# A change to a kernel

A Trainium2 kernel in raw Bass. Each change is traced through the code before it is run; then its result is given, and at the end why.

## The inputs

From the reference program:

~~~python
D_MODEL = 1024
BATCH = 1
SEQ = 512
DEPTH = 2
CHUNK = 64
N_MIXERS = 3
DEEPNORM_ALPHA = (2 * DEPTH) ** 0.25
DEEPNORM_BETA = (8 * DEPTH) ** -0.25
LN_EPS = 1e-5
RMS_EPS = 1e-6
NEG_INF = -1e30
GLA_HEADS = 4
GLA_DK = D_MODEL // 2 // GLA_HEADS
GLA_DV = D_MODEL // GLA_HEADS
GLA_GATE_RANK = 16
GLA_TAU = 16.0
GLA_HK = GLA_HEADS * GLA_DK
GLA_HV = GLA_HEADS * GLA_DV
RPA_HEADS = 16
RPA_HEAD_DIM = D_MODEL // RPA_HEADS
RPA_LEFT_CHUNKS = 8
RPA_BAND = (RPA_LEFT_CHUNKS + 1) * CHUNK
RPA_MAX_REL = 128
MLA_HEADS = 8
MLA_NOPE = 128
MLA_ROPE = 64
MLA_V = 128
MLA_Q_RANK = 384
MLA_KV_RANK = 256
MLA_QK = MLA_NOPE + MLA_ROPE
ROPE_BASE = 10000.0
Q_BLOCK = 128
FFN_HIDDEN = -(-8 * D_MODEL // (3 * 256)) * 256
N_GLA = len(range(0, DEPTH, N_MIXERS))
N_RPA = len(range(1, DEPTH, N_MIXERS))
N_MLA = len(range(2, DEPTH, N_MIXERS))
kernel_name = "hybrid_gla_chunkrel_mla_deepnorm"
_drawn_inputs = setup_inputs
def setup_inputs(seed: int = 0) -> dict:
    key = jax.random.key(seed)
    ks = jax.random.split(key, 20)
    D = D_MODEL
    gla_cols = 2 * GLA_HK + 2 * GLA_HV + GLA_GATE_RANK
    mla_cols = MLA_Q_RANK + MLA_KV_RANK + MLA_ROPE
    return {
        "x": jax.random.normal(ks[0], (BATCH, SEQ, D), jnp.float32),
        "gla_w_in": _w(ks[1], (N_GLA, D, gla_cols), D),
        "gla_w_gate_up": _w(ks[2], (N_GLA, GLA_GATE_RANK, GLA_HK), GLA_GATE_RANK),
        "gla_b_gate": 0.1 * jax.random.normal(ks[3], (N_GLA, GLA_HK), jnp.float32),
        "gla_norm_g": 1.0 + 0.02 * jax.random.normal(ks[4], (N_GLA, GLA_HV), jnp.float32),
        "gla_w_out": _w(ks[5], (N_GLA, GLA_HV, D), GLA_HV, DEEPNORM_BETA),
        "rpa_w_in": _w(ks[6], (N_RPA, D, 3 * D), D),
        "rpa_rel_bias": 0.5 * jax.random.normal(ks[7], (N_RPA, RPA_HEADS, 2 * RPA_MAX_REL + 1), jnp.float32),
        "rpa_w_out": _w(ks[8], (N_RPA, D, D), D, DEEPNORM_BETA),
        "mla_w_in": _w(ks[9], (N_MLA, D, mla_cols), D),
        "mla_q_norm_g": 1.0 + 0.02 * jax.random.normal(ks[10], (N_MLA, MLA_Q_RANK), jnp.float32),
        "mla_kv_norm_g": 1.0 + 0.02 * jax.random.normal(ks[11], (N_MLA, MLA_KV_RANK), jnp.float32),
        "mla_w_uq": _w(ks[12], (N_MLA, MLA_Q_RANK, MLA_HEADS * MLA_QK), MLA_Q_RANK),
        "mla_w_ukv": _w(ks[13], (N_MLA, MLA_KV_RANK, MLA_HEADS * (MLA_NOPE + MLA_V)), MLA_KV_RANK),
        "mla_w_out": _w(ks[14], (N_MLA, MLA_HEADS * MLA_V, D), MLA_HEADS * MLA_V, DEEPNORM_BETA),
        "ffn_w_in": _w(ks[15], (DEPTH, D, 2 * FFN_HIDDEN), D),
        "ffn_w_out": _w(ks[16], (DEPTH, FFN_HIDDEN, D), FFN_HIDDEN, DEEPNORM_BETA),
        "ln_g": 1.0 + 0.02 * jax.random.normal(ks[17], (DEPTH, 2, D), jnp.float32),
        "ln_b": 0.02 * jax.random.normal(ks[18], (DEPTH, 2, D), jnp.float32),
    }
def setup_inputs(seed=0):
    import zlib
    import numpy as np
    out = dict(_drawn_inputs(seed))
    spreads = {}
    factors = {'gla_b_gate': 6.384, 'gla_norm_g': 8.0, 'rpa_rel_bias': 2.886}
    for name, (base, spread) in spreads.items():
        noise = np.random.default_rng([zlib.crc32(name.encode()), seed]).standard_normal(out[name].shape)
        drawn = base * np.exp(spread * noise) if base else spread * noise
        out[name] = __import__('jax').numpy.asarray(drawn.astype(out[name].dtype))
    for name, factor in factors.items():
        out[name] = (out[name] * factor).astype(out[name].dtype)
    return out
~~~

## The kernel

This version passes the check below. Parts that the changes do not touch are left out, as marked.

~~~python
from contextlib import ExitStack
import numpy as np
import concourse.bass as bass
from concourse import mybir
F32 = mybir.dt.float32
F32R = mybir.dt.float32r
I32 = mybir.dt.int32
ALU = mybir.AluOpType
ACT = mybir.ActivationFunctionType
AX = mybir.AxisListType
P = 128
D_MODEL = 1024
SEQ = 512
DEPTH = 2
CHUNK = 64
ALPHA = (2 * DEPTH) ** 0.25
LN_EPS = 1e-5
NEG_INF = -1e30
KD = D_MODEL // P
TILES = SEQ // P
HALF = 512
# ... lines 22 to 28 left out
GLA_HV = GLA_HEADS * GLA_DV
RPA_HEADS = 16
# ... lines 31 to 36 stand in the diff
RING = 4
RAWS = 2
GLA_V = 0
GLA_R = GLA_V + KD
GLA_QK = GLA_R + KD
GLA_OUT = GLA_QK + 2 * GLA_HEADS
# ... lines 43 to 50 stand in the diff
TAIL = 4
def build_program(nc, a):
    ctx = ExitStack()
    with ctx:
# ... lines 55 to 57 left out
        def sb(name, shape, dt=F32):
            size = 4
            for s in shape[1:]:
                size *= s
            at = place[0]
            place[0] += (size + 31) // 32 * 32
            return sb_at(name, shape, dt, at)
        def sem(name):
            return ctx.enter_context(nc.semaphore(name))
        raw = sb("raw", [P, RAWS, 2, SLAB])
        w_hi = sb("w_hi", [P, RING, SLAB], F32R)
        w_lo = sb("w_lo", [P, RING, SLAB], F32R)
        t_hi = sb("t_hi", [P, KD, SEQ], F32R)
        t_lo = sb("t_lo", [P, KD, SEQ], F32R)
# ... lines 72 to 79 left out
        gate_s = sb("gate_s", [P, 2, SEQ])
        prod_at = place[0]
# ... lines 82 to 89 stand in the diff
        mv = sb("mv", [P, TILES, 2])
        var_eps = sb("var_eps", [P, TILES])
        rstd = sb("rstd", [P, TILES])
# ... lines 93 to 100 left out
        UNITS = RPA_HEADS * TILES
        neg_max = sb("neg_max", [P, UNITS])
        row_sum = sb("row_sum", [P, UNITS])
        inv_sum = sb("inv_sum", [P, UNITS])
        def carve(start, end):
            at = [start]
            def get(name, shape, dt=F32):
                size = 4
                for s in shape[1:]:
                    size *= s
                t = sb_at(name, shape, dt, at[0])
                at[0] += size
                assert at[0] <= end, name
                return t
            return get, at
        get, at = carve(region, region_end)
# ... lines 117 to 128 left out
        get, _ = carve(rg_at, region_end)
# ... lines 130 to 132 left out
        get, _ = carve(on_at, region_end)
        x_t = get("x_t", [P, KD, SEQ])
        get, _ = carve(on_at, region_end)
        g_e = get("g_e", [P, GLA_HEADS, SEQ])
        g_c = get("g_c", [P, GLA_HEADS, SEQ])
        get, _ = carve(kt_at, region_end)
        g_low = get("g_low", [GLA_RANK, SEQ])
        w_up = get("w_up", [GLA_RANK, GLA_HK])
        norm_g = sb_at("norm_g", [P, D_MODEL], F32, gate_at)
        keep = sb_at("keep", [P, SEQ], F32, prod_at)
# ... lines 143 to 155 stand in the diff
        get, _ = carve(gb_at, region)
        r_p = get("r_p", [P, 4, SEQ])
        assert place[0] <= nc.sbuf_usable_end, (place[0], nc.sbuf_usable_end)
        bank = [ctx.enter_context(nc.psum_tensor(f"bank{i}", [P, HALF], F32)) for i in range(8)]
        raw_full = [sem(f"raw_full{i}") for i in range(RAWS)]
        first_full = sem("first_full")
        hi_done = sem("hi_done")
# ... lines 163 to 169 stand in the diff
        h_full = sem("h_full")
        small_full = sem("small_full")
# ... lines 172 to 210 left out
        o_stats = sem("o_stats")
        o_rstd = sem("o_rstd")
# ... lines 213 to 225 stand in the diff
        v_lo_done = sem("v_lo_done")
        p_scaled = sem("p_scaled")
# ... lines 228 to 231 left out
        o_copied = sem("o_copied")
        o_hi = sem("o_hi")
        o_lo = sem("o_lo")
# ... lines 235 to 237 left out
        LN_BANKS = [[(6, 7), (2, 3), (4, 5), (0, 1)], [(4, 5), (0, 1), (2, 3), (6, 7)],
                    [(0, 1), (2, 3), (4, 5), (6, 7)], [(4, 5), (6, 7), (0, 1), (2, 3)]]
# ... lines 240 to 245 stand in the diff
                return slice(t + 1, t + 1 + 5 * t + 1, 5)
            return slice(15 - 5 * t, 15 + t + 1, 6)
# ... lines 248 to 274 left out
        def _(act):
            def split_hi(n, i=None):
                if n >= SLABS:
                    return
                pair = n // 2
                more = 0 if i is None else i
                if n == 0:
                    act.wait_ge(first_full, 16)
                else:
                    act.wait_ge(raw_full[pair % RAWS], more * 16 + 16 * (pair // RAWS + 1))
                if n >= RING:
                    act.wait_ge(slab_done, more * RING + (n - RING + 1))
                nc.scalar.activation(w_hi[:, n % RING, :], raw[:, pair % RAWS, n % 2, :], ACT.Copy).then_inc(hi_done, 1)
# ... lines 288 to 309 left out
            def out_projection(n0, slabs, ln):
                banks = LN_BANKS[ln]
                for k in range(slabs - TAIL):
                    split_hi(n0 + k + RING)
                behind = n0 + slabs - TAIL + RING
                if ln == 3:
                    return
                turned_high(ln, 0, banks)
                split_hi(behind)
                split_hi(behind + 1)
                turned_high(ln, 1, banks)
                split_hi(behind + 2)
                split_hi(behind + 3)
                turned_high(ln, 2, banks)
                turned_high(ln, 3, banks)
            def feed_forward(f, n0):
                def body(i, first):
                    for c in range(2):
                        act.wait_ge(slab_done, i * RING + (n0 + 2 * c + 1))
# ... lines 329 to 334 left out
                        nc.scalar.activation(a_hi[:, bass.ds(i * 2 + c, 1), :], prod[:, bass.ds(c, 1), :],
                                             ACT.Copy).then_inc(a_hi_done[f], 1)
# ... lines 337 to 339 left out
            load_gb(0)
            for i in range(4):
# ... lines 342 to 349 stand in the diff
            token_major(0, GLA_V, lambda half, t: 4 * half + t, lambda half, t, b: nc.scalar.activation(
                g_v[:, t, half * HALF:(half + 1) * HALF], b[:, :], ACT.Copy))
            act.wait_ge(low_done, 1)
            nc.scalar.activation(g_low[:, :], bank[0][0:GLA_RANK, :], ACT.Copy).then_inc(low_out, 1)
# ... lines 354 to 357 left out
            nc.scalar.activation(g_e[:, :, :], g_e[:, :, :], ACT.Exp, scale=-1.0).then_inc(act_step, 1)
# ... lines 359 to 362 left out
            nc.scalar.activation(g_q[:, :, :], g_c[:, :, :], ACT.Exp, scale=1.0 / GLA_TAU).then_inc(exps_done, 1)
# ... lines 364 to 401 left out
                        turned_high(GLA_YT, done, GLA_Y_BANKS)
                normalise_o(t)
# ... lines 404 to 443 stand in the diff
                if hd >= 2 and t == 0:
                    act.wait_ge(pv_done, hd - 1)
                nc.scalar.activation(pt_hi[:, weight_blocks(s), :],
                                     bank[4 + s % 2][:, 0:(t + 1) * P].rearrange("p (j c) -> p j c", c=P),
                                     ACT.Copy).then_inc(p_hi, 1)
            def pair_high(p):
                if p == 0:
                    act.wait_ge(slab_done, RPA_OUT)
                act.wait_ge(o_copied, 2 * p + 2)
                nc.scalar.activation(t_hi[:, p, :], r_o[:, p, :], ACT.Copy).then_inc(o_hi, 1)
            def last_pair_high(hd):
                rows = slice(hd * RPA_D, (hd + 1) * RPA_D)
                act.wait_ge(pv_done, RPA_HEADS - 1 + hd)
                nc.scalar.activation(t_hi[rows, RPA_PAIRS - 1, :], bank[6 + hd][rows, :], ACT.Copy).then_inc(last_hi, 1)
            act.wait_ge(normed[1], TILES)
            for s in range(UNITS + 2):
                p, step, t = s // (2 * TILES), s % (2 * TILES), s % TILES
                if s < UNITS:
                    act.wait_ge(max_done, s + 1)
                    if s >= 4:
                        act.wait_ge(p_turned, s - 3)
                    nc.scalar.activation(r_p[:, s % 4, 0:(t + 1) * P], bank[2 + s % 2][:, 0:(t + 1) * P], ACT.Exp,
                                         bias=neg_max[:, s:s + 1], accum_out=row_sum[:, s:s + 1]).then_inc(exp_done, 1)
# ... lines 467 to 482 stand in the diff
            last_pair_high(1)
            out_projection(RPA_OUT, KD, 2)
# ... lines 485 to 488 left out
        def _(pool):
            steps = [0]
            def own(ins):
                steps[0] += 1
                ins.then_inc(pool_step, 1)
                pool.wait_ge(pool_step, steps[0])
            def split_lo(n, i=None):
                if n >= SLABS:
                    return
                more = 0 if i is None else i
                pair = n // 2
                pool.wait_ge(hi_done, more * RING + (n + 1))
                nc.gpsimd.tensor_tensor(w_lo[:, n % RING, :], raw[:, pair % RAWS, n % 2, :],
                                        w_hi[:, n % RING, :].bitcast(F32), ALU.subtract).then_inc(lo_done, 1)
# ... lines 503 to 506 left out
            def out_projection(n0, slabs, ln):
                for k in range(slabs - TAIL):
                    split_lo(n0 + k + RING)
                behind = n0 + slabs - TAIL + RING
                ln_rstd(ln, 0)
                ln_rstd(ln, 1)
                split_lo(behind)
                ln_rstd(ln, 2)
                split_lo(behind + 1)
                split_lo(behind + 2)
                ln_rstd(ln, 3)
                split_lo(behind + 3)
            def feed_forward(n0):
                with pool.Fori(0, KF // 2) as i:
# ... lines 521 to 538 stand in the diff
                split_lo(n)
            for n in range(GLA_V, GLA_R):
                split_lo(n + RING)
            for half in range(2):
                for k in range(KD // 2):
                    split_lo(GLA_R + half * (KD // 2) + k + RING)
                for t in range(TILES):
                    cols = slice(half * HALF, (half + 1) * HALF)
                    pool.wait_ge(tok_out[1], half * TILES + t + 1)
                    nc.gpsimd.tensor_tensor(g_rg[:, t, cols], g_rg[:, t, cols], norm_g[:, cols], ALU.mult).then_inc(rg_done, 1)
            for n in range(GLA_QK, GLA_OUT):
                split_lo(n + RING)
            for t in range(TILES):
                pool.wait_ge(o_stats, t + 1)
                own(nc.gpsimd.tensor_scalar(var_eps_o[:, t, :], mv_o[:, t, :, 1], LN_EPS, None, ALU.add))
                nc.gpsimd.tensor_tensor(rstd_o[:, t, :], var_eps_o[:, t, :], minus_half[:, :], ALU.pow).then_inc(o_rstd, 1)
            out_projection(GLA_OUT, KD, 0)
            feed_forward(FFN_IN[0])
            out_projection(FFN_OUT[0], KF, 1)
            for n in range(RPA_V, RPA_OUT):
                split_lo(n + RING)
            for p in range(RPA_PAIRS - 1):
                pool.wait_ge(o_hi, p + 1)
                nc.gpsimd.tensor_tensor(t_lo[:, p, :], r_o[:, p, :], t_hi[:, p, :].bitcast(F32), ALU.subtract).then_inc(o_lo, 1)
            out_projection(RPA_OUT, KD, 2)
            feed_forward(FFN_IN[1])
            out_projection(FFN_OUT[1], KF, 3)
        @block.vector
        def _(dve):
            steps = [0]
            def own(ins):
                steps[0] += 1
                ins.then_inc(dve_step, 1)
                dve.wait_ge(dve_step, steps[0])
# ... lines 573 to 580 left out
            def layer_norm(ln, n_end):
                banks = LN_BANKS[ln]
                def residual(t):
# ... lines 584 to 589 left out
                    for half in range(2):
                        cols = slice(half * HALF, (half + 1) * HALF)
# ... lines 592 to 594 left out
                    ins = nc.vector.bn_aggr(mv[:, t, :], bn[:, t, :])
# ... lines 596 to 635 left out
            for i in range(4):
                dve.wait_ge(x_hi, i + 1)
                nc.vector.tensor_tensor(t_lo[:, 2 * i:2 * i + 2, :], x_t[:, 2 * i:2 * i + 2, :],
                                        t_hi[:, 2 * i:2 * i + 2, :].bitcast(F32), ALU.subtract).then_inc(x_lo, 1)
            dve.wait_ge(wg_ready, 1)
            dve.wait_ge(zeroed, 2)
            nc.vector.tensor_tensor(wg_lo[:, :, 0:GLA_RANK], wg_raw[:, :, :], wg_hi[:, :, 0:GLA_RANK].bitcast(F32),
                                    ALU.subtract).then_inc(wg_ready, 1)
            for hd in range(GLA_HEADS):
                dve.wait_ge(abs_done, hd + 1)
                if hd == 0:
                    dve.wait_ge(x_lo, 4)
                nc.vector.tensor_scalar(g_c[:, hd, :], bank[hd][:, :], b_gate[:, hd:hd + 1], 0.0, ALU.add, ALU.min).then_inc(min_done, 1)
# ... lines 649 to 655 stand in the diff
            cum = g_c[:, :, :].rearrange("p h (c i) -> p (h c) i", i=CHUNK)
            nc.vector.tensor_tensor(g_e[:, :, :].rearrange("p h (c i) -> p (h c) i", i=CHUNK),
                                    cum[:, :, CHUNK - 1:CHUNK].to_broadcast([P, GLA_HEADS * CHUNKS, CHUNK]), cum,
                                    ALU.subtract).then_inc(rest_done, 1)
            dve.wait_ge(exps_done, 4)
            for hd in range(GLA_HEADS):
                b_q, b_k = bank[4 + 2 * (hd % 2)], bank[5 + 2 * (hd % 2)]
                dve.wait_ge(slab_done, GLA_QK + 2 * hd + 1)
                nc.vector.scalar_tensor_tensor(out=g_q[:, hd, :], in0=b_q[:, :], scalar=GLA_DK ** -0.5, in1=g_q[:, hd, :],
                                               op0=ALU.mult, op1=ALU.mult).then_inc(qk_scaled, 1)
                dve.wait_ge(slab_done, GLA_QK + 2 * hd + 2)
                nc.vector.tensor_tensor(g_ki[:, hd, :], b_k[:, :], g_ki[:, hd, :], ALU.mult).then_inc(qk_scaled, 1)
                nc.vector.tensor_tensor(g_ke[:, hd, :], b_k[:, :], g_ke[:, hd, :], ALU.mult).then_inc(qk_scaled, 1)
# ... lines 669 to 674 left out
            def update_state(c):
# ... lines 676 to 683 left out
                for hd in range(GLA_HEADS):
# ... lines 685 to 688 left out
                    else:
                        last = nc.vector.scalar_tensor_tensor(
                            out=new, in0=g_state[:, c % 2, hd, :], scalar=decay[:, hd * CHUNKS + c:hd * CHUNKS + c + 1],
# ... lines 692 to 698 stand in the diff
                    dve.wait_ge(rg_done, 2 * TILES)
                nc.vector.tensor_tensor(g_on[:, t, :], g_on[:, t, :], g_rg[:, t, :], ALU.mult).then_inc(y_done, 1)
            mask_scores(0)
            for t in range(TILES):
# ... lines 703 to 721 left out
                nc.vector.scalar_tensor_tensor(out=shift_o[:, t, :], in0=mv_o[:, t, :, 0], scalar=-1.0,
                                               in1=rstd_o[:, t, :], op0=ALU.mult, op1=ALU.mult).then_inc(shift_done, 1)
# ... lines 724 to 727 left out
            feed_forward(0, FFN_IN[0])
            layer_norm(1, RPA_V)
# ... lines 730 to 750 stand in the diff
                own(nc.vector.reciprocal(inv_sum[:, s:s + 1], row_sum[:, s:s + 1]))
                w = r_p[:, s % 4, 0:(t + 1) * P]
                nc.vector.tensor_scalar(w, w, inv_sum[:, s:s + 1], None, ALU.mult).then_inc(p_scaled, 1)
            def weights_low(s):
                t = s % TILES
                dve.wait_ge(p_hi, s + 1)
                nc.vector.tensor_tensor(pt_lo[:, weight_blocks(s), :],
                                        bank[4 + s % 2][:, 0:(t + 1) * P].rearrange("p (j c) -> p j c", c=P),
                                        pt_hi[:, weight_blocks(s), :].bitcast(F32), ALU.subtract).then_inc(p_lo, 1)
            def head_out(hd):
                p, rows = hd // 2, slice(hd % 2 * RPA_D, (hd % 2 + 1) * RPA_D)
                o = bank[6 + hd % 2][rows, :]
                if p < RPA_PAIRS - 1:
                    dve.wait_ge(pv_done, hd + 1)
                    nc.vector.tensor_copy(r_o[rows, p, :], o).then_inc(o_copied, 1)
                else:
                    dve.wait_ge(last_hi, hd % 2 + 1)
                    nc.vector.tensor_tensor(t_lo[rows, p, :], o, t_hi[rows, p, :].bitcast(F32), ALU.subtract).then_inc(o_copied, 1)
            for half in range(2):
                for t in range(TILES):
                    cols = slice(half * HALF, (half + 1) * HALF)
                    dve.wait_ge(tok_out[2], half * TILES + t + 1)
                    nc.vector.tensor_tensor(r_v_lo[:, t, cols], bank[RPA_V_BANKS[4 * half + t]][:, :],
# ... lines 774 to 801 stand in the diff
            head_out(RPA_HEADS - 1)
# ... lines 803 to 806 left out
        def _(pe):
            def three(out, l_hi, l_lo, r_hi, r_lo, start, stop, skip=False):
                nc.tensor.matmul(out, l_hi, r_hi, start=start, stop=False, skip_group_check=skip)
                nc.tensor.matmul(out, l_hi, r_lo, start=False, stop=False, skip_group_check=skip)
                return nc.tensor.matmul(out, l_lo, r_hi, start=False, stop=stop, skip_group_check=skip)
            def columns_piece(n, b, ks, toks=slice(0, SEQ)):
                s = n % RING
                for k in ks:
                    cols = slice(k * P, (k + 1) * P)
                    last = three(bank[b][:, toks], w_hi[:, s, cols], w_lo[:, s, cols], t_hi[:, k, toks], t_lo[:, k, toks],
                                 k == 0, k == KD - 1)
                return last
            def token_major(which, n0, bank_of, free=None, behind_ln=None):
                def part(half, kk, t):
                    n = n0 + half * (KD // 2) + kk
                    for j in range(2):
# ... lines 823 to 825 left out
                        toks = slice(t * P, (t + 1) * P)
                        cols = slice(j * HALF, (j + 1) * HALF)
# ... lines 828 to 832 left out
                for half in range(2):
                    groups = [(0, 1), (2, 3)] if half == 0 and behind_ln is not None else [(0, 1, 2, 3)]
                    for g, tiles in enumerate(groups):
                        for kk in range(KD // 2):
# ... lines 837 to 845 left out
                            if g == len(groups) - 1:
                                last.then_inc(slab_done, 1)
# ... lines 848 to 854 left out
                    last.then_inc(turned[which], 1)
# ... lines 856 to 870 stand in the diff
                        if g == 0:
# ... lines 872 to 877 stand in the diff
                        if g == len(groups) - 1:
                            last.then_inc(slab_done, 1)
                        else:
                            beside(k)
                for t in range(TILES):
                    for k in range(slabs - TAIL, slabs):
                        if t == 0:
                            pe.wait_ge(lo_done, n0 + k + 1)
                            ready(k)
                        last = part(k, t)
                        if t == TILES - 1:
                            last.then_inc(slab_done, 1)
                        if k == slabs - TAIL // 2 - 1 and t >= 2 and ln < 3:
                            turn_normed(ln, t - 2)
                    if t < TILES - 1:
                        last.then_inc(acc_done[ln], 1)
# ... lines 894 to 939 left out
            def ke_and_scores(t):
                toks = slice(t * P, (t + 1) * P)
# ... lines 942 to 948 left out
            def updates(c):
                t, rows = c // 2, slice((c % 2) * CHUNK, (c % 2 + 1) * CHUNK)
# ... lines 951 to 956 left out
            def inter(c):
                rows = slice((c % 2) * CHUNK, (c % 2 + 1) * CHUNK)
                for hd in range(GLA_HEADS):
                    last = nc.tensor.matmul(bank[hd // 2][rows, (hd % 2) * GLA_DV:(hd % 2 + 1) * GLA_DV],
                                            g_q[:, hd, c * CHUNK:(c + 1) * CHUNK], g_state[:, c % 2, hd, :],
                                            start=False, stop=True, skip_group_check=True)
                last.then_inc(inter_done, 1)
# ... lines 964 to 970 stand in the diff
            pe.wait_ge(tok_out[1], 2 * TILES)
# ... lines 972 to 1013 left out
            def ffn_out(f, ln):
# ... lines 1015 to 1018 left out
                        pe.wait_ge(prod_done[f], KF)
# ... lines 1020 to 1059 stand in the diff
                if s >= 2:
                    pe.wait_ge(p_lo, s - 1)
# ... lines 1062 to 1065 left out
            def weights_v(hd, js):
                p = hd // 2
                for j in js:
                    if j == 0:
                        pe.wait_ge(p_lo, TILES * (hd + 1))
                        if hd >= 2:
                            pe.wait_ge(o_copied, hd - 1)
                    blocks, cols = key_blocks(hd % 2, j), slice(p * P, (p + 1) * P)
                    last = three(bank[6 + hd % 2][:, j * P:SEQ], r_v_hi[:, j, cols], r_v_lo[:, j, cols],
# ... lines 1075 to 1083 stand in the diff
                if s < UNITS:
# ... lines 1085 to 1104 stand in the diff
                if t == 3:
                    pe.wait_ge(o_copied, RPA_HEADS)
            def rpa_beside(k):
                if k == 0:
# ... lines 1109 to 1115 stand in the diff
    m = w.shape[1] // P
    return w.reshape(KD, P, m, P).transpose(2, 1, 0, 3).reshape(m, P, SLAB)
def _rows(w):
    return w.reshape(-1, P, SLAB)
def _token_major(w):
    return w.reshape(KD // 2, 2, P, 2, HALF).transpose(3, 0, 2, 1, 4).reshape(KD, P, SLAB)
def _paired(x, y):
    return np.stack([x, y], axis=1).reshape(-1, P, SLAB)
def kernel(x, gla_w_in, gla_w_gate_up, gla_b_gate, gla_norm_g, gla_w_out,
# ... lines 1125 to 1133 left out
    r_in = np.asarray(rpa_w_in)[0]
    ffn_in, ffn_out = np.asarray(ffn_w_in), np.asarray(ffn_w_out)
    def ffn(i):
        return [_paired(_columns(ffn_in[i][:, :FFN]), _columns(ffn_in[i][:, FFN:])), _rows(ffn_out[i])]
    stream = np.concatenate(
        [_token_major(g_in[:, k_end:v_end]), _token_major(g_in[:, v_end:r_end]),
# ... lines 1140 to 1146 stand in the diff
    last = rel[:, 2 * RPA_MAX_REL:]
    arrays = {
        "stream": np.ascontiguousarray(stream.reshape(SLABS // 2, 2, P, SLAB).transpose(0, 2, 1, 3)),
        "x": np.ascontiguousarray(x2),
        "x_t": np.ascontiguousarray(x2.T.reshape(KD, P, SEQ).transpose(1, 0, 2)),
        "w_gate_down": np.ascontiguousarray(g_in[:, r_end:].reshape(KD, P, GLA_RANK).transpose(1, 0, 2)),
# ... lines 1153 to 1164 stand in the diff
    return r.results[0]["out"].reshape(1, SEQ, D_MODEL)
~~~

## The check

Each version is built for the chip and then run in the instruction-level simulator with its race detector on. The run must end, and the outputs must be finite and agree with the reference within bounds. A version can fail by a data race, a semaphore race, a deadlock, NaN or inf, wrong values, a read of memory that it has not written, or a refusal by the build. The simulator fills memory that was never written with NaN and refuses most reads of bytes that still belong to an earlier tile.

## Change 1, to the kernel above

~~~diff
--- before.py
+++ after.py
@@ -31,6 +31,7 @@
 RPA_D = D_MODEL // RPA_HEADS
 RPA_PAIRS = RPA_HEADS // 2
 RPA_MAX_REL = 128
+BIAS_ROW = 3 * P
 FFN = -(-8 * D_MODEL // (3 * 256)) * 256
 KF = FFN // P
 SLAB = 1024
@@ -43,8 +44,8 @@
 FFN_IN = [GLA_OUT + KD, 0]
 FFN_OUT = [FFN_IN[0] + 2 * KF, 0]
 RPA_V = FFN_OUT[0] + KF
-RPA_QK = RPA_V + KD
-RPA_OUT = RPA_QK + 2 * RPA_PAIRS
+RPA_KQ = RPA_V + KD
+RPA_OUT = RPA_KQ + 2 * RPA_PAIRS
 FFN_IN[1] = RPA_OUT + KD
 FFN_OUT[1] = FFN_IN[1] + 2 * KF
 SLABS = FFN_OUT[1] + KF
@@ -82,8 +83,6 @@
         prod = sb("prod", [P, 2, SEQ])
         prod_end = place[0]
         ident = sb("ident", [P, P])
-        flip = sb("flip", [P, P], F32R)
-        flip_f = sb("flip_f", [P, P])
         causal = sb("causal", [P, GLA_HEADS, P])
         minus_half = sb("minus_half", [P, GLA_HEADS])
         bn = sb("bn", [P, TILES, 12])
@@ -143,13 +142,10 @@
         get, _ = carve(region, prod_end)
         r_v_hi = get("r_v_hi", [P, TILES, D_MODEL], F32R)
         r_v_lo = get("r_v_lo", [P, TILES, D_MODEL], F32R)
-        r_q_hi = get("r_q_hi", [P, 2, SEQ], F32R)
-        r_q_lo = get("r_q_lo", [P, 2, SEQ], F32R)
-        r_k_hi = get("r_k_hi", [P, 2, SEQ], F32R)
-        r_k_lo = get("r_k_lo", [P, 2, SEQ], F32R)
-        b_raw = get("b_raw", [P, 2, 2, 2 * P])
-        b_hi = get("b_hi", [P, 2, 2, 2 * P], F32R)
-        b_lo = get("b_lo", [P, 2, 2, 2 * P], F32R)
+        r_q = get("r_q", [P, 2, 2, SEQ], F32R)
+        r_k_hi = get("r_k_hi", [P, 2, 2, SEQ], F32R)
+        r_k_lo = get("r_k_lo", [P, 2, 2, SEQ], F32R)
+        r_b = get("r_b", [P, 2, 2, 2 * P])
         pt_hi = get("pt_hi", [P, TILES * (TILES + 1), P], F32R)
         pt_lo = get("pt_lo", [P, TILES * (TILES + 1), P], F32R)
         r_o = get("r_o", [P, RPA_PAIRS - 1, SEQ])
@@ -163,7 +159,6 @@
         lo_done = sem("lo_done")
         slab_done = sem("slab_done")
         consts = sem("consts")
-        flip_done = sem("flip_done")
         x_full = [sem(f"x_full{i}") for i in range(4)]
         x_hi = sem("x_hi")
         x_lo = sem("x_lo")
@@ -213,13 +208,14 @@
         shift_done = sem("shift_done")
         o_out = sem("o_out")
         y_done = sem("y_done")
+        rows_full = sem("rows_full")
         far_full = sem("far_full")
         bias_full = [sem("bias_full0"), sem("bias_full1")]
-        bias_sub = sem("bias_sub")
-        bias_hi = sem("bias_hi")
-        bias_lo = sem("bias_lo")
-        rqk_hi = sem("rqk_hi")
-        rqk_lo = sem("rqk_lo")
+        s_biased = sem("s_biased")
+        k_hi_done = sem("k_hi_done")
+        k_lo_done = sem("k_lo_done")
+        q_hi_done = sem("q_hi_done")
+        q_lo_done = sem("q_lo_done")
         s_done = sem("s_done")
         max_done = sem("max_done")
         exp_done = sem("exp_done")
@@ -240,6 +236,10 @@
         GLA_Y_BANKS = [(4, 5), (2, 3), (4, 5), (0, 1)]
         GATE_BANKS, UP_BANKS = [(6, 7), (0, 1)], [(2, 3), (2, 3)]
         RPA_V_BANKS = [4, 5, 0, 1, 2, 3, 6, 7]
+        def own_half(hd):
+            return slice(hd * RPA_D, (hd + 1) * RPA_D)
+        def other_half(hd):
+            return own_half(1 - hd)
         def weight_blocks(s):
             hd, t = s // TILES % 2, s % TILES
             if hd == 0:
@@ -342,8 +342,6 @@
                 split_hi(i)
                 act.wait_ge(x_full[i], 16)
                 nc.scalar.activation(t_hi[:, 2 * i:2 * i + 2, :], x_t[:, 2 * i:2 * i + 2, :], ACT.Copy).then_inc(x_hi, 1)
-            act.wait_ge(consts, 8)
-            nc.scalar.activation(flip[:, :], flip_f[:, :], ACT.Copy).then_inc(flip_done, 1)
             act.wait_ge(small_full, 64)
             act.wait_ge(zeroed, 2)
             nc.scalar.activation(wg_hi[:, :, 0:GLA_RANK], wg_raw[:, :, :], ACT.Copy).then_inc(wg_ready, 1)
@@ -404,40 +402,40 @@
             turned_high(GLA_YT, TILES - 1, GLA_Y_BANKS)
             out_projection(GLA_OUT, KD, 0)
             load_gb(1)
+            act.dma_start(a["bias_rows"], bass.AP(a["rel_bias"].tensor, 0, [[BIAS_ROW, RPA_HEADS], [0, P], [1, BIAS_ROW]])
+                          ).then_inc(rows_full, 16)
             feed_forward(0, FFN_IN[0])
             out_projection(FFN_OUT[0], KF, 1)
             def load_bias(p):
                 if p >= 2:
-                    act.wait_ge(bias_hi, p - 1)
-                    act.wait_ge(bias_lo, p - 1)
+                    act.wait_ge(s_biased, 2 * TILES * (p - 1))
                 for hd in range(2):
-                    tab = a["rel_bias"]
-                    start = (2 * p + hd) * 3 * P
-                    act.dma_start(b_raw[:, p % 2, hd, :], bass.AP(tab.tensor, start, [[1, P], [1, 2 * P]])).then_inc(
-                        bias_full[p % 2], 16)
-            def bias_high(p):
-                act.wait_ge(bias_sub, p + 1)
+                    start = (2 * p + hd) * P * BIAS_ROW + P - 1
+                    act.dma_start(r_b[:, p % 2, hd, :], bass.AP(a["bias_rows"].tensor, start, [[BIAS_ROW - 1, P], [1, 2 * P]])
+                                  ).then_inc(bias_full[p % 2], 16)
+            def k_high(p):
+                act.wait_ge(slab_done, RPA_KQ + 2 * p + 1)
                 if p >= 2:
                     act.wait_ge(s_done, 2 * TILES * (p - 1))
-                nc.scalar.activation(b_hi[:, p % 2, :, :], b_raw[:, p % 2, :, :], ACT.Copy).then_inc(bias_hi, 1)
-            def rpa_high(p, is_k):
-                n = RPA_QK + 2 * p + is_k
-                act.wait_ge(slab_done, n + 1)
-                if p >= 2:
-                    act.wait_ge(s_done, 2 * TILES * (p - 1))
-                if is_k:
-                    nc.scalar.activation(r_k_hi[:, p % 2, :], bank[1][:, :], ACT.Copy).then_inc(rqk_hi, 1)
-                else:
-                    nc.scalar.activation(r_q_hi[:, p % 2, :], bank[0][:, :], ACT.Copy, scale=RPA_D ** -0.5).then_inc(rqk_hi, 1)
-                split_hi(n + RING)
+                for hd in range(2):
+                    rows = own_half(hd)
+                    for out_rows in (rows, other_half(hd)):
+                        nc.scalar.activation(r_k_hi[out_rows, p % 2, hd, :], bank[0][rows, :], ACT.Copy).then_inc(k_hi_done, 1)
+                split_hi(RPA_KQ + 2 * p + RING)
+            def q_high(p):
+                act.wait_ge(slab_done, RPA_KQ + 2 * p + 2)
+                for hd in range(2):
+                    rows = own_half(hd)
+                    nc.scalar.activation(r_q[rows, p % 2, hd, :], bank[1][rows, :], ACT.Copy, scale=RPA_D ** -0.5).then_inc(q_hi_done, 1)
+                split_hi(RPA_KQ + 2 * p + 1 + RING)
+            act.wait_ge(rows_full, 16)
             act.dma_start(far_bias[:, :], a["far_bias"].partition_broadcast(P)).then_inc(far_full, 16)
             load_bias(0)
             load_bias(1)
             token_major(2, RPA_V, lambda half, t: RPA_V_BANKS[4 * half + t], lambda half, t, b: nc.scalar.activation(
                 r_v_hi[:, t, half * HALF:(half + 1) * HALF], b[:, :], ACT.Copy))
-            bias_high(0)
-            rpa_high(0, 0)
-            rpa_high(0, 1)
+            k_high(0)
+            q_high(0)
             def weights_high(s):
                 hd, t = s // TILES, s % TILES
                 act.wait_ge(p_turned, s + 1)
@@ -467,16 +465,14 @@
                 if s >= 2:
                     weights_high(s - 2)
                 if p + 1 < RPA_PAIRS:
-                    if step == 1:
-                        bias_high(p + 1)
                     if step == 3:
-                        rpa_high(p + 1, 0)
-                        if p + 2 < RPA_PAIRS:
-                            load_bias(p + 2)
+                        k_high(p + 1)
                     if step == 6:
-                        rpa_high(p + 1, 1)
-                elif 1 <= step and s < UNITS:
-                    pair_high(step - 1)
+                        q_high(p + 1)
+                if p >= 1 and step == 1 and p + 1 < RPA_PAIRS:
+                    load_bias(p + 1)
+                if 2 * TILES * (RPA_PAIRS - 1) <= s < UNITS and step < RPA_PAIRS - 1:
+                    pair_high(step)
             act.wait_ge(p_turned, UNITS)
             load_gb(2)
             last_pair_high(0)
@@ -521,18 +517,15 @@
                     for c in range(RING):
                         split_lo(n0 + c + RING, i)
             nc.gpsimd.memset(ident[:, :], 0.0).then_inc(consts, 1)
-            nc.gpsimd.memset(flip_f[:, :], 0.0).then_inc(consts, 1)
             nc.gpsimd.memset(causal[:, :, :], 1.0).then_inc(consts, 1)
             nc.gpsimd.memset(minus_half[:, :], -0.5).then_inc(consts, 1)
             nc.gpsimd.memset(keep[:, :], 1.0).then_inc(consts, 1)
-            pool.wait_ge(consts, 5)
+            pool.wait_ge(consts, 4)
             nc.gpsimd.affine_select(out=ident[:, :], in_=ident[:, :], compare_op=ALU.not_equal, fill=1.0, base=0,
                                     pattern=[[-1, P]], channel_multiplier=1).then_inc(consts, 1)
             nc.gpsimd.affine_select(out=causal[:, :, :], in_=causal[:, :, :], compare_op=ALU.is_ge, fill=0.0, base=0,
                                     pattern=[[0, GLA_HEADS], [1, P]], channel_multiplier=-1).then_inc(consts, 1)
-            nc.gpsimd.affine_select(out=flip_f[:, :], in_=flip_f[:, :], compare_op=ALU.not_equal, fill=1.0,
-                                    base=-(P - 1), pattern=[[1, P]], channel_multiplier=1).then_inc(consts, 1)
-            pool.wait_ge(consts, 8)
+            pool.wait_ge(consts, 6)
             nc.gpsimd.memset(causal[0:CHUNK, :, CHUNK:P], 0.0).then_inc(consts, 1)
             nc.gpsimd.memset(keep[:, :].rearrange("p (c i) -> p c i", i=CHUNK)[:, :, 0:1], 0.0).then_inc(consts, 1)
             for n in range(RING):
@@ -649,7 +642,7 @@
             dve.wait_ge(min_done, GLA_HEADS)
             dve.wait_ge(log_done, 1)
             own(nc.vector.tensor_tensor(g_c[:, :, :], g_c[:, :, :], g_e[:, :, :], ALU.subtract))
-            dve.wait_ge(consts, 10)
+            dve.wait_ge(consts, 8)
             for hd in range(GLA_HEADS):
                 nc.vector.tensor_tensor_scan(g_c[:, hd, :], keep[:, :], g_c[:, hd, :], 0.0, ALU.mult, ALU.add).then_inc(cum_done, 1)
             dve.wait_ge(cum_done, GLA_HEADS)
@@ -692,7 +685,7 @@
                             in1=upd, op0=ALU.mult, op1=ALU.add)
                 last.then_inc(state_done, 1)
             dve.wait_ge(zeroed, 3)
-            dve.wait_ge(consts, 10)
+            dve.wait_ge(consts, 8)
             def gate_o(t):
                 dve.wait_ge(o_out, t + 1)
                 if t == 0:
@@ -730,21 +723,33 @@
             def bias_relative(p):
                 dve.wait_ge(bias_full[p % 2], 32 * (p // 2 + 1))
                 for hd in range(2):
-                    own(nc.vector.tensor_scalar(b_raw[:, p % 2, hd, :], b_raw[:, p % 2, hd, :],
+                    own(nc.vector.tensor_scalar(r_b[:, p % 2, hd, :], r_b[:, p % 2, hd, :],
                                                 far_bias[:, 2 * p + hd:2 * p + hd + 1], None, ALU.subtract))
-                nc.vector.memset(b_raw[CHUNK:P, p % 2, :, P + CHUNK:2 * P], NEG_INF).then_inc(bias_sub, 1)
-            def bias_low(p):
-                dve.wait_ge(bias_hi, p + 1)
-                nc.vector.tensor_tensor(b_lo[:, p % 2, :, :], b_raw[:, p % 2, :, :], b_hi[:, p % 2, :, :].bitcast(F32),
-                                        ALU.subtract).then_inc(bias_lo, 1)
-            def rpa_low(p, is_k):
-                dve.wait_ge(rqk_hi, 2 * p + is_k + 1)
-                if is_k:
-                    ins = nc.vector.tensor_tensor(r_k_lo[:, p % 2, :], bank[1][:, :], r_k_hi[:, p % 2, :].bitcast(F32), ALU.subtract)
-                else:
-                    ins = nc.vector.scalar_tensor_tensor(out=r_q_lo[:, p % 2, :], in0=bank[0][:, :], scalar=RPA_D ** -0.5,
-                                                         in1=r_q_hi[:, p % 2, :].bitcast(F32), op0=ALU.mult, op1=ALU.subtract)
-                ins.then_inc(rqk_lo, 1)
+                own(nc.vector.memset(r_b[0:CHUNK, p % 2, :, P + CHUNK:2 * P], NEG_INF))
+            def k_low(p):
+                for hd in range(2):
+                    rows = own_half(hd)
+                    dve.wait_ge(k_hi_done, 4 * p + 2 * hd + 2)
+                    for out_rows in (rows, other_half(hd)):
+                        nc.vector.tensor_tensor(r_k_lo[out_rows, p % 2, hd, :], bank[0][rows, :],
+                                                r_k_hi[rows, p % 2, hd, :].bitcast(F32), ALU.subtract).then_inc(k_lo_done, 1)
+            def q_low(p):
+                for hd in range(2):
+                    rows = own_half(hd)
+                    dve.wait_ge(q_hi_done, 2 * p + hd + 1)
+                    nc.vector.scalar_tensor_tensor(out=r_q[other_half(hd), p % 2, hd, :], in0=bank[1][rows, :],
+                                                   scalar=RPA_D ** -0.5, in1=r_q[rows, p % 2, hd, :].bitcast(F32),
+                                                   op0=ALU.mult, op1=ALU.subtract).then_inc(q_lo_done, 1)
+            def max_scores(s):
+                p, hd, t = s // (2 * TILES), s // TILES % 2, s % TILES
+                keys = (t + 1) * P
+                near = min(keys, 2 * P)
+                dve.wait_ge(s_done, s + 1)
+                blk = bank[2 + s % 2][:, keys - near:keys]
+                nc.vector.tensor_tensor(blk, blk, r_b[:, p % 2, hd, 2 * P - near:2 * P], ALU.add).then_inc(s_biased, 1)
+                dve.wait_ge(s_biased, s + 1)
+                nc.vector.tensor_reduce(neg_max[:, s:s + 1], bank[2 + s % 2][:, 0:keys], AX.X, ALU.max,
+                                        negate=True).then_inc(max_done, 1)
             def scale_weights(s):
                 t = s % TILES
                 dve.wait_ge(exp_done, s + 1)
@@ -774,28 +779,23 @@
                                             r_v_hi[:, t, cols].bitcast(F32), ALU.subtract).then_inc(v_lo_done, 1)
             dve.wait_ge(far_full, 16)
             bias_relative(0)
-            bias_low(0)
-            rpa_low(0, 0)
-            rpa_low(0, 1)
+            k_low(0)
+            q_low(0)
             for s in range(UNITS + 2):
                 p, step, t = s // (2 * TILES), s % (2 * TILES), s % TILES
                 if s < UNITS:
-                    dve.wait_ge(s_done, s + 1)
-                    nc.vector.tensor_reduce(neg_max[:, s:s + 1], bank[2 + s % 2][:, 0:(t + 1) * P], AX.X, ALU.max,
-                                            negate=True).then_inc(max_done, 1)
+                    max_scores(s)
                 if p + 1 < RPA_PAIRS:
-                    if step == 0:
+                    if step == 3:
+                        k_low(p + 1)
+                    if step == 5:
                         bias_relative(p + 1)
-                    if step == 2:
-                        bias_low(p + 1)
-                    if step == 4:
-                        rpa_low(p + 1, 0)
                 if 1 <= s <= UNITS:
                     scale_weights(s - 1)
                 if s >= 2:
                     weights_low(s - 2)
                 if p + 1 < RPA_PAIRS and step == 6:
-                    rpa_low(p + 1, 1)
+                    q_low(p + 1)
                 if s >= 2 * TILES and t == 0 and s < UNITS:
                     head_out(s // TILES - 2)
             head_out(RPA_HEADS - 2)
@@ -856,15 +856,17 @@
             def turn_normed(ln, t):
                 pe.wait_ge(normed[ln], t + 1)
                 turn(ln, t, h, LN_BANKS[ln])
-            def out_projection(n0, slabs, l_hi, l_lo, ln, ready, free, first=None, beside=None):
+            def out_part(n0, slabs, l_hi, l_lo, ln, k, t):
+                toks = slice(t * P, (t + 1) * P)
+                s = (n0 + k) % RING
+                for half in range(2):
+                    cols = slice(half * HALF, (half + 1) * HALF)
+                    last = three(bank[LN_BANKS[ln][t][half]][:, :], l_hi[:, k, toks], l_lo[:, k, toks],
+                                 w_hi[:, s, cols], w_lo[:, s, cols], k == 0, k == slabs - 1)
+                return last
+            def out_projection(n0, slabs, l_hi, l_lo, ln, ready, free, first=None, beside=None, early=False):
                 def part(k, t):
-                    toks = slice(t * P, (t + 1) * P)
-                    s = (n0 + k) % RING
-                    for half in range(2):
-                        cols = slice(half * HALF, (half + 1) * HALF)
-                        last = three(bank[LN_BANKS[ln][t][half]][:, :], l_hi[:, k, toks], l_lo[:, k, toks],
-                                     w_hi[:, s, cols], w_lo[:, s, cols], k == 0, k == slabs - 1)
-                    return last
+                    return out_part(n0, slabs, l_hi, l_lo, ln, k, t)
                 groups = [(0, 1), (2, 3)] if first else [(0, 1, 2, 3)]
                 for g, tiles in enumerate(groups):
                     for k in range(slabs - TAIL):
@@ -872,6 +874,8 @@
                             pe.wait_ge(lo_done, n0 + k + 1)
                             ready(k)
                         for t in tiles:
+                            if early and t == 0:
+                                continue
                             if k == 0:
                                 free(t)
                             last = part(k, t)
@@ -964,7 +968,7 @@
             def turn_y(t):
                 pe.wait_ge(y_done, t + 1)
                 turn(GLA_YT, t, g_on, GLA_Y_BANKS)
-            pe.wait_ge(consts, 10)
+            pe.wait_ge(consts, 8)
             pe.wait_ge(qk_scaled, 3 * GLA_HEADS)
             pe.wait_ge(tok_out[0], 2 * TILES)
             ke_and_scores(0)
@@ -1020,40 +1024,33 @@
                 out_projection(FFN_OUT[f], KF, a_hi, a_lo, ln, hidden_ready, banks_free)
             ffn_out(0, 1)
             token_major(2, RPA_V, lambda half, t: RPA_V_BANKS[4 * half + t], behind_ln=1)
-            def qk_pieces(p):
-                for is_k in range(2):
-                    n = RPA_QK + 2 * p + is_k
+            def kq_pieces(p):
+                for is_q in range(2):
+                    n = RPA_KQ + 2 * p + is_q
                     for k in range(KD):
-                        yield n, is_k, k, p
-            def qk_piece(n, is_k, k, p):
+                        yield n, is_q, k, p
+            def kq_piece(n, is_q, k, p):
                 if k == 0:
                     pe.wait_ge(lo_done, n + 1)
                     if p >= 1:
-                        pe.wait_ge(rqk_lo, 2 * (p - 1) + is_k + 1)
+                        pe.wait_ge(q_lo_done if is_q else k_lo_done, 2 * p if is_q else 4 * p)
                     else:
-                        pe.wait_ge(v_lo_done, is_k + 3)
-                last = columns_piece(n, is_k, [k])
+                        pe.wait_ge(v_lo_done, is_q + 3)
+                last = columns_piece(n, is_q, [k])
                 if k == KD - 1:
                     last.then_inc(slab_done, 1)
             def scores(s):
                 p, hd, t = s // (2 * TILES), s // TILES % 2, s % TILES
-                rows = slice(hd * RPA_D, (hd + 1) * RPA_D)
                 toks = slice(t * P, (t + 1) * P)
                 keys = (t + 1) * P
-                out = bank[2 + s % 2]
-                if s % (2 * TILES) == 0:
-                    pe.wait_ge(rqk_lo, 2 * p + 2)
-                    pe.wait_ge(bias_lo, p + 1)
+                out = bank[2 + s % 2][:, 0:keys]
+                if t == 0:
+                    pe.wait_ge(q_lo_done, 2 * p + hd + 1)
+                    pe.wait_ge(k_lo_done, 4 * p + 2 * hd + 2)
                 if s >= 2:
                     pe.wait_ge(exp_done, s - 1)
-                three(out[:, 0:keys], r_q_hi[rows, p % 2, toks], r_q_lo[rows, p % 2, toks],
-                      r_k_hi[rows, p % 2, 0:keys], r_k_lo[rows, p % 2, 0:keys], True, False, True)
-                near = min(keys, 2 * P)
-                nc.tensor.matmul(out[:, keys - near:keys], flip[:, :], b_hi[:, p % 2, hd, 2 * P - near:2 * P],
-                                 start=False, stop=False, skip_group_check=True)
-                last = nc.tensor.matmul(out[:, keys - near:keys], flip[:, :], b_lo[:, p % 2, hd, 2 * P - near:2 * P],
-                                        start=False, stop=True, skip_group_check=True)
-                last.then_inc(s_done, 1)
+                nc.tensor.matmul(out, r_q[:, p % 2, hd, toks], r_k_hi[:, p % 2, hd, 0:keys], start=True, stop=False)
+                nc.tensor.matmul(out, r_q[:, p % 2, hd, toks], r_k_lo[:, p % 2, hd, 0:keys], start=False, stop=True).then_inc(s_done, 1)
             def turn_weights(s):
                 hd, t = s // TILES, s % TILES
                 pe.wait_ge(p_scaled, s + 1)
@@ -1075,9 +1072,14 @@
                                  pt_hi[:, blocks, :], pt_lo[:, blocks, :], j == 0, j == TILES - 1, True)
                     if j == TILES - 1:
                         last.then_inc(pv_done, 1)
-            for piece in qk_pieces(0):
-                qk_piece(*piece)
-            pe.wait_ge(flip_done, 1)
+            def rpa_out_ready(k):
+                if k < RPA_PAIRS - 1:
+                    pe.wait_ge(o_lo, k + 1)
+                else:
+                    pe.wait_ge(o_copied, RPA_HEADS)
+            OUT_STEPS = (1, 2, 5, 6)
+            for piece in kq_pieces(0):
+                kq_piece(*piece)
             pe.wait_ge(v_lo_done, 2 * TILES)
             for s in range(UNITS + 1):
                 p, step = s // (2 * TILES), s % (2 * TILES)
@@ -1085,20 +1087,21 @@
                     scores(s)
                     if p + 1 < RPA_PAIRS:
                         if step == 0:
-                            pieces = list(qk_pieces(p + 1))
+                            pieces = list(kq_pieces(p + 1))
                         for piece in pieces[(16 * step) // 7:(16 * (step + 1)) // 7]:
-                            qk_piece(*piece)
+                            kq_piece(*piece)
                 if s >= 2:
                     turn_weights(s - 2)
                 if s >= TILES + 2 and s % TILES == 2:
                     weights_v(s // TILES - 1, (0,))
                 if s >= TILES + 2 and s % TILES == 3:
                     weights_v(s // TILES - 1, (1, 2, 3))
-            def rpa_out_ready(k):
-                if k < RPA_PAIRS - 1:
-                    pe.wait_ge(o_lo, k + 1)
-                else:
-                    pe.wait_ge(o_copied, RPA_HEADS)
+                if p == RPA_PAIRS - 1 and step in OUT_STEPS:
+                    k = OUT_STEPS.index(step)
+                    pe.wait_ge(lo_done, RPA_OUT + k + 1)
+                    rpa_out_ready(k)
+                    pe.wait_ge(q_lo_done, RPA_HEADS)
+                    out_part(RPA_OUT, KD, t_hi, t_lo, 2, k, 0)
             def rpa_out_free(t):
                 if t == 1:
                     pe.wait_ge(exp_done, UNITS)
@@ -1109,7 +1112,7 @@
                     turn_weights(UNITS - 1)
                 if k == 1:
                     weights_v(RPA_HEADS - 1, range(TILES))
-            out_projection(RPA_OUT, KD, t_hi, t_lo, 2, rpa_out_ready, rpa_out_free, TAIL, rpa_beside)
+            out_projection(RPA_OUT, KD, t_hi, t_lo, 2, rpa_out_ready, rpa_out_free, TAIL, rpa_beside, early=True)
             feed_forward(1, FFN_IN[1], 2)
             ffn_out(1, 3)
 def _columns(w):
@@ -1140,7 +1143,7 @@
          _paired(_columns(g_in[:, :q_end]), _columns(g_in[:, q_end:k_end])), _rows(np.asarray(gla_w_out)[0])]
         + ffn(0)
         + [_token_major(r_in[:, 2 * D_MODEL:]),
-           _paired(_columns(r_in[:, :D_MODEL]), _columns(r_in[:, D_MODEL:2 * D_MODEL])), _rows(np.asarray(rpa_w_out)[0])]
+           _paired(_columns(r_in[:, D_MODEL:2 * D_MODEL]), _columns(r_in[:, :D_MODEL])), _rows(np.asarray(rpa_w_out)[0])]
         + ffn(1))
     assert stream.shape == (SLABS, P, SLAB)
     rel = np.asarray(rpa_rel_bias)[0]
@@ -1153,12 +1156,13 @@
         "w_gate_up": np.ascontiguousarray(np.asarray(gla_w_gate_up)[0]),
         "b_gate": np.ascontiguousarray(np.asarray(gla_b_gate)[0].reshape(GLA_HEADS, P).T),
         "norm_g": np.ascontiguousarray(np.asarray(gla_norm_g)[0]),
-        "rel_bias": np.ascontiguousarray(np.concatenate([rel, np.repeat(last, 3 * P - rel.shape[1], axis=1)], axis=1)[:, ::-1]),
+        "rel_bias": np.ascontiguousarray(np.concatenate([rel, np.repeat(last, BIAS_ROW - rel.shape[1], axis=1)], axis=1)[:, ::-1]),
         "far_bias": np.ascontiguousarray(last[:, 0]),
         "ln_gb": np.ascontiguousarray(np.stack([np.asarray(ln_g), np.asarray(ln_b)], axis=2).reshape(2 * DEPTH, 2, D_MODEL)),
     }
     nc = bacc.Bacc("TRN2", target_bir_lowering=False, num_devices=1)
     aps = {n: nc.dram_tensor(n, v.shape, mybir.dt.from_np(v.dtype), kind="ExternalInput").ap() for n, v in arrays.items()}
+    aps["bias_rows"] = nc.dram_tensor("bias_rows", (RPA_HEADS, P, BIAS_ROW), F32, kind="Internal").ap()
     aps["out"] = nc.dram_tensor("out", (SEQ, D_MODEL), F32, kind="ExternalOutput").ap()
     build_program(nc, aps)
     r = run_bass_kernel_spmd(nc, [arrays], core_ids=[0])
~~~

### Trace

1. Hunks in order.
- `BIAS_ROW` = 384; `RPA_QK` renamed `RPA_KQ`; stream now K slab first, Q second.
- `flip`, `flip_f`, `flip_done` removed; `consts` waits 5→4, 8→6, 10→8.
- New tiles `r_q`, `r_k_hi`, `r_k_lo` [P,2,2,SEQ] F32R, `r_b` [P,2,2,256]; new semaphores `rows_full`, `s_biased`, `k_/q_ hi/lo_done`.
- ACT: DRAM-to-DRAM DMA into `bias_rows`; `load_bias` skewed; `k_high` (bank 0), `q_high` (bank 1); loop steps moved.
- DVE: `bias_relative`, `k_low`, `q_low`, `max_scores` (adds bias into bank 2/3).
- PE: `out_part`, `early`, `kq_piece`, two-matmul `scores`, early tile-0 projection at `OUT_STEPS`.

2. `consts`: four memsets (4), two selects (6), two memsets (8). All waits match.

3. Space in `carve(region, prod_end)`, bytes per partition. Before: 32768 + 4×4096 + 3×4096 + 20480 + 14336 = 96256. After: 32768 + 3×8192 + 4096 + 20480 + 14336 = 96256. Equal, so the assert holds.

4. Bias table. `bias_rows[h,r,:]` = `rel_bias[h,:]`; the step-0 dim is on the source, a repeat that the Trainium skill's "DMA: Bandwidth & Descriptors" permits. `load_bias` address: h·128·384 + 127 + 383·i + j = row i, column 127 − i + j, range 0..382. Largest for h=15: 15·49152 + 127 + 48641 + 255 = 15·49152 + 49023, inside. Before, `b_raw[r,j]` = table[r+j] and the flip gave query i row 127−i: the same entry. The mask moves from rows 64:128 (flipped) to 0:64, consistent. `act.wait_ge(rows_full, 16)` precedes both first loads.

5. Reuse of `r_b`. `load_bias(q)` for q=2..7 issues at s=8(q−1)+1 and waits `s_biased` ≥ 8(q−1): q=2 needs 8, the last add of pair 0. Does `bias_relative(q−2)` also precede? It is `own`-waited on DVE before those adds. `bias_relative(q)` at s=8(q−1)+5 waits 32·(q//2+1): slot 0 reaches 32, 64, 96, 128 for q=0,2,4,6. The next load on a slot is gated behind the consumer, so no value is met by two loads.

6. K/Q counts. `k_high(p)` adds 4, `k_low(p)` waits 4p+2 and 4p+4; `q_high` adds 2, `q_low` waits 2p+1, 2p+2. `scores` at t=0 waits `q_lo_done` 2p+hd+1 and `k_lo_done` 4p+2hd+2, covering both halves of each operand; all 128 rows of the three tiles are written. `kq_piece` for pair p waits 4p or 2p, the full evacuation of pair p−1. The product is (q_hi+q_lo)·k_hi + (q_hi+q_lo)·k_lo, correct.

7. Write-after-read on slot p%2. `k_high(p)` waits `s_done` ≥ 8(p−1). `q_high(p)` has no such wait but follows `k_high(p)` on ACT, whose wait blocked the queue; `q_low`, `k_low` inherit it through `*_hi_done`. Closed. `q_low` has one PSUM and one SBUF input, so the two-SBUF-input start-partition rule in "VectorE: DVE Perf Modes" does not apply; its output moves by 64 partitions with 64 active, and the Trainium skill does not say that such a shift is refused.

8. Bank 0 in `k_high`/`k_low`, p=0. ACT issues four copies: two read `bank[0][0:64]`, two read `bank[0][64:128]`. DVE starts hd=0 at `k_hi_done` ≥ 2, reading `bank[0][0:64]` while ACT copies 3 and 4 read `bank[0][64:128]` with nothing between them. Is that a collision? "PSUM — Partial Sum Buffer" states that two engines collide per bank × 32-partition quadrant, reads included, and that different quadrants of one bank run clean. DVE has quadrants 0-1, ACT 2-3. DVE hd=1 waits for 4. Bank 1 splits the same way: `q_low` hd=0 at 1 reads rows 0:64 beside ACT on rows 64:128. Legal on the chip; a stricter per-bank check in the simulator remains a risk, as the old code waited for the whole copy. `last_pair_high`/`head_out` use separate banks and give no evidence either way.

9. `max_scores`. The add follows `s_done` s+1; the reduce waits `s_biased` s+1; Exp waits `max_done`; `scores(s+2)` waits `exp_done` s+1. With `start=True` on the first matmul, the DVE write leaves no stale sum. Chain complete.

10. Cycle test, pair p<7. K pieces 0..7 of p+1: bounds 0,2,4,6,9,11,13,16, so K ends at step 3 (pieces 6..8), Q ends at step 6; step 7 slices 16:18, empty. PE step 3: `scores`, piece 8 waits `lo_done` and `q_lo_done` 2(p+1), given at step 6 of p−1. ACT step 3: exp, `weights_high(s−2)` needs `turn_weights(s−2)` after those pieces, then `k_high`. DVE step 3: `max_scores`, `k_low` waits ACT, which needs `p_turned` s−1, needing `p_scaled` s−1, issued at DVE step 2, and `p_lo` s−3, also step 2... `weights_low(s−4)` gives s−3 at iteration s−2. `weights_high` with t==0 waits `pv_done` hd−1: at step 2/6 only, from `weights_v` at an earlier step 3/7. `lo_done` n+1 for piece 8 needs `split_hi(n)`, issued in `q_high` two pairs back. No cycle. Step 6 mirrors the old code.

11. Early projection. `pair_high(step)` at s=56..62, step 0..6; s=64,65 excluded. `pair_high(0)` waits `slab_done` ≥ `RPA_OUT`, reached at PE s=54, so `t_hi` is free of projection reads. `o_copied` ≥ 2p+2: `head_out(hd)` at s=4(hd+2); p=0..5 need head 11 at s=52; p=6 needs head 13 at s=60, after `weights_v(13)` at s=59, before ACT s=62. PE s=57,58,61,62 run k=0..3 into `LN_BANKS[2][0]` = (0,1). k=0 waits `o_lo` 1 (ACT s=56, needing only PE s=56), `lo_done` `RPA_OUT`+1..4 from `split_hi` in `k_high/q_high(6),(7)` (indices 16..19 past `RPA_KQ`). Pool issues those splits before the `o_hi` loop. Are banks 0 and 1 free? `q_lo_done` ≥ 16 is `q_low(7)` completion, issued on DVE after `k_low(7)`; ACT reads are covered by the hi semaphores. The last `k_low` read of bank 0 is ordered only by DVE's in-order queue, and PE s=56/60 waits give `k_lo_done` 30 before s=57, not 32. Vector queues are strict FIFO and the later instruction's completion follows it; closed.

12. `early`. KD−TAIL = 4, matching four early k. Group (0,1) skips t=0, `last` comes from t=1, `beside(k)` runs. Ring slots of `RPA_OUT`..+3 are released only by group (2,3). The tail k=4..7 accumulates on banks 0/1, untouched meanwhile: turns use 4/5, values 6/7, scores 2/3. `free(0)` had no printed wait. Lines 872-873 are the printed waits.

13. Weighing. Counts, addresses, space and cycles close. The riskiest new accesses are the same-bank, different-quadrant reads of step 8, which the bank × quadrant rule allows, and the early write to banks 0/1, closed by `pe.wait_ge(q_lo_done, RPA_HEADS)`. No certain fault was found; the forecast is a pass, with a bank conflict or a refused partition shift as the remaining risks.

Verdict before the run: it passes the check (chance of passing: 66 in 100).

### Result

The version passed the check.

## Why change 1 passed

A near version failed with a data race:

~~~text
RaceCondition: Serialization hazard (Pool instruction with Q7 core 4 writing SBUF partitions 64-79 then Pool instruction with Q7 core 0 writing SBUF partitions 64-79): the earlier instruction is Pool instruction #155 and engine Pool is only synchronized with Pool instructions through #152 when the current instruction issues; two Q7 cores both reading, or both writing, the same 16 SBUF partitions at the same time can corrupt data and hang the Pool engine (seen on trn2 hardware). Make the Pool engine wait for the earlier instruction's completion before it issues the current one.
Earlier instruction:
[cut]
~~~

From that version to this one:

~~~diff
--- before.py
+++ after.py
@@ -215,5 +215,4 @@
         k_hi_done = sem("k_hi_done")
         k_lo_done = sem("k_lo_done")
-        k_twice = sem("k_twice")
         q_hi_done = sem("q_hi_done")
         q_lo_done = sem("q_lo_done")
@@ -421,5 +420,6 @@
                 for hd in range(2):
                     rows = own_half(hd)
-                    nc.scalar.activation(r_k_hi[rows, p % 2, hd, :], bank[0][rows, :], ACT.Copy).then_inc(k_hi_done, 1)
+                    for out_rows in (rows, other_half(hd)):
+                        nc.scalar.activation(r_k_hi[out_rows, p % 2, hd, :], bank[0][rows, :], ACT.Copy).then_inc(k_hi_done, 1)
                 split_hi(RPA_KQ + 2 * p + RING)
             def q_high(p):
@@ -549,13 +549,6 @@
             feed_forward(FFN_IN[0])
             out_projection(FFN_OUT[0], KF, 1)
-            for n in range(RPA_V, RPA_KQ):
+            for n in range(RPA_V, RPA_OUT):
                 split_lo(n + RING)
-            for p in range(RPA_PAIRS):
-                for hd in range(2):
-                    pool.wait_ge(k_hi_done, 2 * p + hd + 1)
-                    nc.gpsimd.tensor_copy(r_k_hi[other_half(hd), p % 2, hd, :],
-                                          r_k_hi[own_half(hd), p % 2, hd, :].bitcast(F32)).then_inc(k_twice, 1)
-                split_lo(RPA_KQ + 2 * p + RING)
-                split_lo(RPA_KQ + 2 * p + 1 + RING)
             for p in range(RPA_PAIRS - 1):
                 pool.wait_ge(o_hi, p + 1)
@@ -737,5 +730,5 @@
                 for hd in range(2):
                     rows = own_half(hd)
-                    dve.wait_ge(k_hi_done, 2 * p + hd + 1)
+                    dve.wait_ge(k_hi_done, 4 * p + 2 * hd + 2)
                     for out_rows in (rows, other_half(hd)):
                         nc.vector.tensor_tensor(r_k_lo[out_rows, p % 2, hd, :], bank[0][rows, :],
@@ -1054,5 +1047,4 @@
                 if t == 0:
                     pe.wait_ge(q_lo_done, 2 * p + hd + 1)
-                    pe.wait_ge(k_twice, 2 * p + hd + 1)
                     pe.wait_ge(k_lo_done, 4 * p + 2 * hd + 2)
                 if s >= 2:
~~~

The key halves are where this could most easily have broken. `scores` reads all 128 rows of `r_k_hi[:, p % 2, hd, 0:keys]`, so each head's 64 rows must stand twice. Here ACT writes both copies in `for out_rows in (rows, other_half(hd))`, four increments a pair. `dve.wait_ge(k_hi_done, 4 * p + 2 * hd + 2)` holds `k_low` behind both, and `pe.wait_ge(k_lo_done, 4 * p + 2 * hd + 2)` carries that order to the matmuls.

The near version made the duplicate with `nc.gpsimd.tensor_copy` into `other_half(hd)`. The deciding rule comes from the message: two Q7 cores must not write, or read, the same 16 partitions without a completion wait, a real hazard on trn2. Cores count from the operand's start partition: a full-height write gives partitions 64-79 to core 4, a write starting at 64 gives them to core 0. The pair that fits the message is `split_lo(RPA_V + 7 + RING)` writing `w_lo`, then the copy for p=0, hd=0, whose only wait was on `k_hi_done`, an ACT semaphore. Through `slab_done` and `lo_done` that wait reaches back only to `split_lo(RPA_KQ)`, three splits earlier, which matches the gap from #152 to #155. In the passing kernel `split_lo` neighbours only full-height Pool operands there, so each core keeps its partitions. The Trainium skill's "GPSIMD Engine Reference" agrees that consecutive Pool instructions are no barrier. The passing version is not run on a chip.

The trace in hindsight. Steps 6 to 8 decided it. The first detail below is false; the others stand.
Step 10, "`p_lo` s−3, also step 2": `turn_weights(s-2)` waits `p_lo` s−3, given by `weights_low(s-4)` at step 1.
Step 10, "given at step 6 of p−1": piece 8 of pair p+1 waits `q_lo_done` 2(p+1), given by `q_low(p)` at that step; this stands.
Step 10, "`q_high` two pairs back": piece 8 is a Q slab, split in `q_high(p-1)`; this stands.
Step 12, "`free(0)` had no printed wait" stands, since `rpa_out_free` is printed whole.
The result settles, for build and simulator only, the same-bank different-quadrant reads (step 8), the 64-partition shift (step 7) and the bank 0 order (step 11).

To carry over. When a change copies data across partition halves, check which engine does it: on Pool, an operand starting at partition 64 maps those partitions to different Q7 cores than a neighbouring full-height instruction, so where both read or both write them, a wait that covers the earlier Pool instruction's completion, or an explicit drain, must stand between them.
